# A change to a kernel

A Trainium2 kernel in Tile. Each change is traced through the code before it is run; then its result is given, and at the end why.

## The inputs

From the reference program:

~~~python
D_MODEL = 1024
BATCH = 1
SEQ = 2048
DEPTH = 1
HEAD_DIM = 64
A_Q_HEADS = 8
A_KV_HEADS = 2
A_WINDOW = 128
B_GROUPS = ((128, 1), (512, 4), (2048, 16))
B_HEADS_PER_GROUP = 8
A_WIDTH = A_Q_HEADS * HEAD_DIM
B_WIDTH = B_HEADS_PER_GROUP * HEAD_DIM
N_BRANCHES = 2
N_BUCKETS = 32
MAX_DISTANCE = 1024
REL_HEADS = A_Q_HEADS + len(B_GROUPS) * B_HEADS_PER_GROUP
PROJ_SIZES = (A_WIDTH, A_KV_HEADS * HEAD_DIM, A_KV_HEADS * HEAD_DIM,
              len(B_GROUPS) * B_WIDTH, len(B_GROUPS) * B_WIDTH, len(B_GROUPS) * B_WIDTH,
              A_WIDTH, B_WIDTH, N_BRANCHES * D_MODEL)
IN_WIDTH = sum(PROJ_SIZES)
EPS = 1e-6
NEG_INF = -1e30
kernel_name = "hybrid_gated_window_dilated_attention_block"
_drawn_inputs = setup_inputs
def setup_inputs(seed: int = 0) -> dict:
    key = jax.random.key(seed)
    ks = jax.random.split(key, 16)
    f32 = jnp.float32
    x = jax.random.normal(ks[0], (BATCH, SEQ, D_MODEL), f32)
    norm_gain = 1.0 + 0.02 * jax.random.normal(ks[1], (DEPTH, D_MODEL), f32)
    w_in = jax.random.normal(ks[2], (DEPTH, D_MODEL, IN_WIDTH), f32) * D_MODEL ** -0.5
    q_norm_a = 1.0 + 0.02 * jax.random.normal(ks[3], (DEPTH, HEAD_DIM), f32)
    k_norm_a = 1.0 + 0.02 * jax.random.normal(ks[4], (DEPTH, HEAD_DIM), f32)
    q_norm_b = 1.0 + 0.02 * jax.random.normal(ks[5], (DEPTH, HEAD_DIM), f32)
    k_norm_b = 1.0 + 0.02 * jax.random.normal(ks[6], (DEPTH, HEAD_DIM), f32)
    sink_a = 0.5 * jax.random.normal(ks[7], (DEPTH, A_Q_HEADS), f32)
    rel_bias = 0.5 * jax.random.normal(ks[8], (N_BUCKETS, REL_HEADS), f32)
    w_branch_a = jax.random.normal(ks[9], (DEPTH, A_WIDTH, D_MODEL), f32) * A_WIDTH ** -0.5
    w_branch_b = jax.random.normal(ks[10], (DEPTH, B_WIDTH, D_MODEL), f32) * B_WIDTH ** -0.5
    b_merge = 0.1 * jax.random.normal(ks[11], (DEPTH, N_BRANCHES, D_MODEL), f32)
    w_out = jax.random.normal(ks[12], (DEPTH, D_MODEL, D_MODEL), f32) * D_MODEL ** -0.5
    return {"x": x, "norm_gain": norm_gain, "w_in": w_in, "q_norm_a": q_norm_a,
            "k_norm_a": k_norm_a, "q_norm_b": q_norm_b, "k_norm_b": k_norm_b,
            "sink_a": sink_a, "rel_bias": rel_bias, "w_branch_a": w_branch_a,
            "w_branch_b": w_branch_b, "b_merge": b_merge, "w_out": w_out}
def setup_inputs(seed=0):
    import zlib
    import numpy as np
    out = dict(_drawn_inputs(seed))
    spreads = {}
    factors = {'norm_gain': 8.0,
     'q_norm_a': 8.0,
     'k_norm_a': 8.0,
     'q_norm_b': 8.0,
     'k_norm_b': 8.0,
     'sink_a': 8.0,
     'rel_bias': 3.027,
     'b_merge': 8.0}
    for name, (base, spread) in spreads.items():
        noise = np.random.default_rng([zlib.crc32(name.encode()), seed]).standard_normal(out[name].shape)
        drawn = base * np.exp(spread * noise) if base else spread * noise
        out[name] = jnp.asarray(drawn.astype(out[name].dtype))
    for name, factor in factors.items():
        out[name] = (out[name] * factor).astype(out[name].dtype)
    return out
~~~

## The kernel

This version passes the check below. Parts that the changes do not touch are left out, as marked.

~~~python
from contextlib import ExitStack
import heapq
import numpy as np
import concourse.bass as bass
import concourse.tile as tile
from concourse import mybir
from concourse.masks import make_identity
F32 = mybir.dt.float32
F16 = mybir.dt.float16
I32 = mybir.dt.int32
U16 = mybir.dt.uint16
BF16 = mybir.dt.bfloat16
AF = mybir.ActivationFunctionType
OP = mybir.AluOpType
AX = mybir.AxisListType
PSUM = bass.MemoryType.PSUM
DRAM = bass.MemoryType.DRAM
S = 2048
D = 1024
NT = S // 128
NCH = D // 128
HD = 64
EPS = 1e-6
DIL = (1, 4, 16)
QKE = 2.0 ** -22
PSC = 2.0 ** 14
VSC = 2.0 ** -20
SX = 2.0 ** 10
SE = S + 256
DCS = (3, 1, 5, 0, 4, 2, 7)
NG = 6
KP = 13
def unit_order():
    us = [("A", 0, 0)]
    for p in range(4):
        us.append(("B", p, 1))
        if p == 0:
            us.append(("A", 1, 0))
        us.append(("B", p, 2))
        us.append(("B", p, 0))
    return us
UNITS = unit_order()
NU = len(UNITS)
NPAIR = 8 * NU
EVAC = (0.015, 0.025, 0.099)
NORM = (0.028, 0.136, 0.32, 0.626, 0.744, 0.904, 0.962, 1.033, 1.118)
LS = 2.887
LAGS = {'A': (-0.21, 0.002, 0.019, 0.144, 0.276, 0.337, 0.417), 'B': (-0.156, -0.001, 0.042, 0.169, 0.19, 0.379, 0.525)}
LV = {'A': 1.111, 'B': 1.829}
OUT = 0.007
B_LAST = 0.763
DRAIN = 0.8
A_MERGE = (0.085, 0.258, 0.51, 0.671, 1.503, 0.761)
B_MERGE = (-0.037, 0.133, 0.333, 0.507, 0.665, 1.053)
Y_PART = (-0.097, 0.483, 0.709, 0.893, 0.943)
Y_DMA = (-0.097, 0.45, 0.55, 1.05, 1.13, 1.2, 1.25)
Y_MAX_DMA = (0.026, 1.4, 1.45)
GATE = (-0.123, -0.064, 0.329)
W_STEP = (0.4, 0.465, 1.9, 0.445, 4.197, 0.146, 0.342)
W_MAX = (3.762, 3.892)
G_PREP = (5.907, 6.882, 7.102, 7.671, 7.712, 7.812, 7.942)
N_PREP = (6.3, 7.15, 7.753)
B_GAP = (0.4, 0.138, 0.231)
Y_FREE = 0.15
G_LATE = {6: 0.2, 9: 0.2, 7: 0.2}
Y_MAX = (0.026, 0.815, 0.839)
Y_MAX_A = (0.026, 1.9, 1.95)
X_LOAD = (15.23, 15.24, 18.98, 18.99, 23.61, 30.1, 23.62, 30.09, 30.58, 30.56, 30.55, 30.57, 33.96, 32.57, 32.55, 34.01)
X_SQ = (18.89, 18.9, 18.99, 19, 24.3, 30.11, 24.51, 30.24, 30.89, 30.62, 30.62, 30.62, 37.13, 44.55, 39.37, 40.39)
X_GROUPS = {(0,): (19.24, 19.72, False), (1,): (19.75, 19.76, False), (2, 3): (19.9, 20.54, False), (4, 5, 6, 7): (30.37, 30.48, False), (8, 9, 10, 11): (30.9, 33.71, False), (12, 13, 14, 15): (44.56, 44.57, False)}
X_PE = {0: (19.73, 'DVE', 19.74, 21.64, 21.65, 19.74, 19.88, 23.62), 1: (19.86, 'DVE', 19.87, 19.88, 21.57, 19.87, 20.18, 23.03), 2: (22.35, 'POOL', 24.76, 25.84, 26.01, 23.48, 25.57, 26.5), 3: (22.91, 'DVE', 23.58, 26.05, 27.83, 24.49, 26.48, 26.92), 4: (30.49, 'DVE', 32.46, 34.41, 34.42, 30.51, 31.01, 32.55), 5: (30.61, 'DVE', 33.39, 33.47, 38.01, 32.03, 32.32, 34.66), 6: (30.49, 'DVE', 34.23, 35.31, 36.43, 37.5, 37.74, 39.35), 7: (30.49, 'DVE', 30.88, 30.89, 31.06, 31.89, 32.12, 35.04), 10: (36.95, 'POOL', 41.96, 45.01, 49.86, 38.74, 45.56, 45.57), 13: (44.58, 'POOL', 50.78, 53.44, 61.29, 48.12, 64.82, 66.98)}
X_DMA = {8: (37.42, 37.43, 43.39, 43.4), 9: (36.06, 36.07, 39.46, 46.11), 11: (34.85, 36.01, 38.39, 38.4), 12: (45.91, 47.44, 48.36, 51.17), 14: (48.63, 56.1, 63.34, 63.35), 15: (46.56, 62.9, 60.99, 62.9)}
X_GN = 18.97
X_G = {0: [(18.9, 19.5), (18.98, 19.51), (18.99, 19.52), 20.36, 21.01, (22.18, 21.66), (24.66, 24.75)], 1: [(22.79, 23.6), (24.47, 23.69), (24.48, 24.31), 24.64, 24.67, (25.93, 25.62), (26.36, 26.13)], 2: [(34.02, 34.03), (37.02, 41.25), (44.25, 45.42), 47.43, 64.83, (67.54, 81.0), (67.55, 81.01)]}
X_W = {'ld': [32.56, 33.99, 33.97, 33.98], 'wg': [37.1, 37.13, 48.78, 36.57], 'ws': [47.23, 63.91, 63.05, 53.79], 'wsum': 66.92, 'wp': 67.32, 'wh': [71.31, 71.02, 67.33, 67.96], 'wl': [74.9, 77.74, 79.0, 70.09]}
X_BANK = {(0, 0): 's', (0, 1): 's', (1, 0): 's', (1, 1): 'pv', (2, 1): 'pv', (3, 0): 's', (3, 1): 'pv', (2, 0): 's', (4, 1): 's', (7, 0): 'pv', (7, 1): 'pv', (5, 1): 's', (4, 0): 's', (5, 0): 'pv', (6, 0): 's', (6, 1): 's', (10, 1): 's', (10, 0): 'pv', (13, 1): 's', (13, 0): 'pv'}
X_MM = ((24.96, 0, 0, (0,)), (26.37, 1, 0, (0,)), (28.74, 0, 0, (1,)), (34.42, 1, 0, (1,)), (40.35, 0, 1, (0, 1)), (40.36, 1, 1, (0, 1)), (53.58, 0, 2, (0, 1)), (63.4, 1, 2, (0, 1)), (73.93, 0, 3, (0, 1)), (74.84, 1, 3, (0, 1)))
X_EV = {(0, 0): (33.0, 34.18), (0, 1): (35.07, 38.26), (1, 0): (45.63, 45.64), (1, 1): (55.06, 62.89), (2, 0): (66.33, 66.34), (2, 1): (65.75, 65.76), (3, 0): (77.45, 77.47), (3, 1): (77.29, 86.83)}
X_WARM = ((6.01, 46), (19.8, 14), (20.47, 25))
X_END = (68.1, 71.1, 75.1)
X_TH = 1.2
X_SC = (0.25, 0.25, 0.25, 0.0625)
# ... lines 83 to 92 stand in the diff
T_S = (2.0, 11.0, 0.819, 2.05, 0.75, 1.5, 0.716, 1.3, 0.8, 0.842)
T_H = (11.881, 8.872)
T_GATE = (0.1, 0.008, 0.513, 0.944, 0.964)
T_W = (0.3, 5.5, 1.1, 7.875, 1.443, 16.788, 17.5, 19.246, 0.415, 1.228)
T_WS = (0.0, 2.6, 0.0, 0.035, 0.4)
T_B = (20.026, 6.501, 2.11, 1.274)
T_C = (0.178, 0.1, 0.75, 1.065, 1.676, 0.1, 0.156, 1.343)
T_A = (7.888, 0.23, 2.0, 1.777, 2.465)
T_M = (42.0, 12.0, 2.0, 2.0, 1.0, 1.0)
T_OUT = (0.1, 0.1, 1.431, 2.0)
FILLS = ((2, None, (2, 2, 4, 5)), (3, 0, (8, 9, 10, 12)), (4, 1, (17, 18, 20, 21)), (5, 2, (24, 25, 26, 28)), (6, 4, (40, 41, 42, 44)), (9, 7, (64, 65, 66, 68)), (7, 10, (88, 89, 90, 92)), (8, 13, (116, 116, 118, 118)))
XT_BUFS = 14
RING = 576
KQ_COPY = 0.45
V_SLOTS = 12
PT_BUFS = 4
N_BIAS_A = 384
N_BIAS_B = 256
def block_kernel(tc, x, w_units, w_gate, w_mrg, w_brn, w_out, w_bra, gain, qkg, sink, bias_a, bias_b, b_merge, out):
    nc = tc.nc
    V = nc.vector
    A = nc.scalar
    G = nc.gpsimd
    T = nc.tensor
    es = ExitStack()
    cst = es.enter_context(tc.tile_pool(name="cst", bufs=1))
    xs = ExitStack()
    xp = xs.enter_context(tc.tile_pool(name="xp", bufs=1, side="right"))
    wp = es.enter_context(tc.tile_pool(name="wp", bufs=2))
    us = es.enter_context(tc.tile_pool(name="us", bufs=1))
    pj_p = es.enter_context(tc.tile_pool(name="pj", bufs=2, space=PSUM))
    main = ExitStack()
    sm = main.enter_context(tc.tile_pool(name="sm", bufs=2))
    ubuf = us.tile([128, 192], F32, name="ubuf")
    ucount = [0]
    def ucol():
        ucount[0] += 1
        return ubuf[:, ucount[0] - 1:ucount[0]]
    dr = es.enter_context(tc.tile_pool(name="dr", bufs=1, space=DRAM))
    done = set()
    idf = cst.tile([128, 128], F32, name="idf")
    make_identity(nc, idf[:])
    ones = cst.tile([128, 128], F32, name="ones")
    V.memset(ones[:], 1.0)
    XH = xp.tile([128, NCH, SE], F16, name="XH")
    XL = xp.tile([128, NCH, SE], F16, name="XL")
    gn = cst.tile([128, NCH], F32, name="gn")
    def pow2(mx, name):
        m = sm.tile([128, 1], F32, name="pw_m")
        V.tensor_scalar(m[:], mx, 2.0 ** -14, None, OP.max)
        p = sm.tile([128, 1], F32, name="pw_p")
        V.tensor_scalar(p[:].bitcast(I32), m[:].bitcast(I32), 0x7F800000, None, OP.bitwise_and)
        r = sm.tile([128, 1], F32, name="pw_r")
        V.reciprocal(r[:], p[:])
        s = ucol()
        inv = ucol()
        V.tensor_scalar(s[:], r[:], 2.0 ** 14, None, OP.mult)
        V.tensor_scalar(inv[:], p[:], 2.0 ** -14, None, OP.mult)
        return s, inv
    wtiles, wgs, ws16 = {}, {}, {}
    def raw_tile():
        return wp.tile([128, NCH, 384], F32, name="wraw", bufs=1)
    def w_load(u, parts=(0, 1, 2, 3)):
        if u not in wtiles:
            wtiles[u] = [raw_tile()]
        raw = wtiles[u][0]
        src, n = (w_units[u], 384) if u < NU else (w_mrg[u - NU], 256)
        for i in parts:
            nc.sync.dma_start(out=raw[:, 2 * i:2 * i + 2, :n], in_=src[:, 2 * i:2 * i + 2, :])
    def gains(raw, c0, n):
        v = raw[:, c0:c0 + 2, :n]
        G.tensor_tensor(v, v, gn[:, c0:c0 + 2].unsqueeze(2).to_broadcast([128, 2, n]), OP.mult)
    def w_gain(u, i):
        if u < NU:
            return
        gains(wtiles[u][0], 2 * i, 384 if u < NU else 256)
    held = [False, True]
    def top_halves(v):
        return v.bitcast(BF16).rearrange("p (n k) -> p k n", k=2)[:, 1, :]
    def norm_sum(sq, n=4):
        if held[0]:
            return None
        held[0] = held[1]
        ps = norm_bank[0]()
        T.matmul(ps[:, 0:n], lhsT=top_halves(ones[:]), rhs=top_halves(sq), start=True, stop=True)
        return ps[:, 0:n]
    def norm_pow(ps):
        held[0] = False
        m = sm.tile([128, 1], F32, name="wm1")
        V.tensor_reduce(m[:], ps, AX.X, OP.add)
        V.tensor_scalar(m[:], m[:], 2.0 ** -28, None, OP.max)
# ... lines 184 to 287 left out
    gp = main.enter_context(tc.tile_pool(name="gp", bufs=1))
    s_p = main.enter_context(tc.tile_pool(name="sp", bufs=3, space=PSUM))
    pt_p = main.enter_context(tc.tile_pool(name="pt", bufs=1, space=PSUM))
    norm_bank = [lambda: pt_p.tile([128, 512], F32, name="pt")]
    pv_p = main.enter_context(tc.tile_pool(name="pv", bufs=2, space=PSUM))
    order = ExitStack()
    order.enter_context(tc.manual_schedule())
# ... lines 295 to 352 left out
    def g_step(c, q):
# ... lines 354 to 356 left out
        ps = pj_p.tile([128, 512], F32, name="pj")
# ... lines 358 to 380 left out
    def until(t):
        while heap and heap[0][0] <= t:
            now[0], _, f, args = heapq.heappop(heap)
            f(*args)
    def chain(steps):
        steps = sorted(steps, key=lambda e: e[0])
        done = [0]
        def go(k):
            if done[0] < k or steps[k][1](*steps[k][2:]) is False:
# ... lines 390 to 392 left out
        for k, e in enumerate(steps):
            at(e[0], go, k)
    st = ExitStack()
    sp0 = st.enter_context(tc.tile_pool(name="sp0", bufs=1))
# ... lines 397 to 475 left out
    def warm(n):
        ps = pj_p.tile([128, 512], F32, name="pj")
        v = ones[:].bitcast(F16)
        for _ in range(n):
# ... lines 480 to 488 left out
    for t, (b, engine, *steps) in X_PE.items():
        at(b, x_scale, t, engine)
        for k, d in enumerate(steps):
# ... lines 492 to 516 left out
    banks = {}
    for pos, c, q, halves in X_MM:
        until(pos)
        if (c, q) not in banks:
            banks[c, q] = pj_p.tile([128, 512], F32, name="pj")
        ps = banks[c, q]
# ... lines 523 to 535 left out
    st.close()
    wk = main.enter_context(tc.tile_pool(name="wk", bufs=2, reuse_waits="tile"))
    bp = main.enter_context(tc.tile_pool(name="bp", bufs=1, reuse_waits="tile"))
# ... lines 539 to 598 left out
    class Pair:
# ... lines 600 to 603 left out
        def matmuls(self, i):
            un, (r, c) = self.un, self.subsets[i]
            self.ps[i] = ps = pj_p.tile([128, 512], F32, name="pj")
# ... lines 607 to 614 left out
        def plan(self, e):
            for i in range(2):
                for d, f in zip(EVAC, (self.evac_qk, self.v_hi, self.v_lo)):
                    at(e[i] + d, f, i)
            steps = (self.square, self.stats, self.newton, self.scale, self.gain, self.hi, self.lo, self.swap, self.turn)
            for d, f in zip(NORM, steps):
# ... lines 621 to 685 left out
        def edge(self, r, c, o):
# ... lines 687 to 693 left out
            else:
                first = wk.tile([128, 6, 64], F16, name="kq0", bufs=1)
                A.activation(first[:], ring[:, :, o:o + 64], AF.Copy)
                un.kq[r, un.n] = first, 0
            if c and c + 4 == un.n:
                A.activation(ring[:, :un.nq, o + 512:o + 576], un.kq[r, un.n][0][:, :un.nq, :], AF.Copy)
    class Item:
        def __init__(self, un, r, i, h0):
# ... lines 702 to 717 left out
            self.W = sum(b - a for _, a, b in self.keys)
            self.width = 128 * len(cs)
        def plan(self, s):
            un = self.un
            steps = (self.room, self.logits, self.maxima, self.exps, self.hi, self.lo, self.turn)
            for d, f in zip(LAGS[un.kind], steps):
# ... lines 724 to 737 left out
        def logits(self):
# ... lines 739 to 748 left out
            if un.kind == "A":
                self.sv = [s_p.tile([128, 512], F32, name="s")[:, :self.W] for _ in range(2)]
# ... lines 751 to 837 left out
    class YPart:
# ... lines 839 to 844 left out
        def plan(self, t):
            if t > NPAIR + 1 or self.chunk < 4 and self.q % 2:
                end = Y_PART[3]
                steps = list(zip(Y_PART, (self.load, self.turn, self.gate, self.top, self.store)))
            else:
                end = Y_DMA[5]
                steps = list(zip(Y_DMA, (self.load, self.halves, self.turn_halves, self.join, self.gate, self.top, self.store)))
            steps = [(t + d, f) for d, f in steps]
            if self.q == 3:
                steps += [(t + end + d, f) for d, f in zip(Y_MAX if t > NPAIR + 1 else Y_MAX_A if self.chunk < 4 else Y_MAX_DMA, (self.max1, self.max2, self.max3))]
            chain(steps)
# ... lines 856 to 897 left out
    def a_merge(t, un, za, q):
# ... lines 899 to 920 left out
        for d, f in zip(A_MERGE, (exponents, exps, factors)):
# ... lines 922 to 924 left out
    def b_merge_q(t, un, zz, q):
# ... lines 926 to 957 left out
        for d, f in zip(B_MERGE, (collect, exponents, exps, factors, products, sums)):
# ... lines 959 to 979 left out
    def mg_step(q, k):
        ps = pj_p.tile([128, 512], F32, name="pj")
# ... lines 982 to 984 left out
    for u in range(NU + 1):
        t = 8 * u
        steps = [(t + W_STEP[0] + B_GAP[0] * i, w_load, u + 1, (i,)) for i in range(4)]
        for i in range(4):
            steps += [(t + W_STEP[2] - W_STEP[6] + W_STEP[3] * i, w_gain, u + 1, i),
# ... lines 990 to 992 left out
        chain(steps + [(t + d, f, u + 1) for d, f in zip(W_MAX, (w_sum, w_pow))])
    for c, u, slots in FILLS:
# ... lines 995 to 1002 left out
        chain([(t + G_PREP[1] + .1 * i, g_gain, c, i) for i in range(2)]
              + [(t + d, f, c) for d, f in zip(G_PREP[2:6] + (G_PREP[6] + G_LATE.get(c, 0),), (g_square, g_sum, g_pow, g_hi, g_lo))])
    for k in range(8):
        u = 3 + k
        t = 8 * u
        if all(w != u for _, w, _ in FILLS):
# ... lines 1009 to 1016 left out
    def x_sums(ts, p, c):
        v1, v2, v3, v4 = (sx[:, i].rearrange("p a b -> p (a b)").bitcast(F32) for i in range(4))
        def whole(o, ch, tok):
            tok += 512 * p
            V.tensor_tensor(o, XH[:, ch, tok:tok + 512], XL[:, ch, tok:tok + 512], OP.add)
        def hi(v, i):
            A.activation(sx[:, 4 + i % 3, 0], v, AF.Copy, scale=X_SC[i])
        def lo(v, i):
            V.scalar_tensor_tensor(sx[:, 4 + i % 3, 1], v, X_SC[i], sx[:, 4 + i % 3, 0], OP.mult, OP.subtract)
            at(now[0] + X_SUM[1], store, i)
        def store(i):
            nc.sync.dma_start(out=xsd[p][:, i, c], in_=sx[:, 4 + i % 3])
            done.add(("xs", p, i, c))
        steps = ((whole, v1, c, 1024), (whole, v2, c + 4, 1024), (V.tensor_tensor, v2, v1, v2, OP.add), (hi, v2, 0),
                 (whole, v3, c, 0), (V.tensor_tensor, v1, v3, v1, OP.subtract), (lo, v2, 0), (hi, v1, 2),
                 (V.tensor_tensor, v3, v2, v3, OP.subtract), (hi, v3, 1), (whole, v4, c + 4, 0), (lo, v1, 2),
                 (V.tensor_tensor, v4, v4, v3, OP.subtract), (lo, v3, 1), (hi, v4, 3), (lo, v4, 3))
        for k, (f, *args) in enumerate(steps):
            at(ts[k], f, *args)
    def spread(n, parts):
        total = sum(b - a for a, b in parts)
        out = []
        for k in range(n):
            d = total * k / n
            for a, b in parts:
                if d < b - a:
                    out.append(a + d)
                    break
                d -= b - a
        return out
    def xs_early():
        for o, p, i, c, n in ((0, 0, 1, 0, 4), (4, 1, 2, 2, 2), (6, 1, 0, 3, 1)):
            assert all(("xs", p, i, c + k) in done for k in range(n))
            nc.sync.dma_start(out=sx[:, o:o + n], in_=xsd[p][:, i, c:c + n])
    at(X_SUM[2], xs_early)
    times = spread(128, X_SUM[0])
    for k in range(8):
        x_sums(times[16 * k:16 * k + 16], k // 4, k % 4)
    un, nxt = None, 0.0
    t = 0
    while t < NPAIR or heap or any(k >= t for k in fill):
        u, j = divmod(t, 8)
        steps = [(f, args) for f, *args in fill.pop(t, [])]
        if u < NU:
            if j == 0:
                un = Unit(u)
                at(t + .02, un.bias_load)
                at(t + .6, un.scales)
                at(t + .9, un.bias_scale)
            subs = [divmod(2 * j + i, un.n) for i in range(2)]
            pair = Pair(un, subs)
            e = [t + 3.9 / (7.8 + 5.2 * len(steps)), t + 7.8 / (7.8 + 5.2 * len(steps))]
            pair.plan(e)
            new = [(r, b) for r, c in subs for b in ([c - 1] if c else []) + ([c] if c == un.n - 1 else [])]
            items = [Item(un, r, b, h0) for r, b in new for h0 in ((0, 2) if un.kind == "A" else (0,))]
            for it in items:
                step = .25 if un.kind == "A" else .5
                nxt = max(nxt, t + LS)
                it.plan(nxt)
                nxt += step
            streams = [(e[0] - t, pair.matmuls, 0, None), (e[1] - e[0], pair.matmuls, 1, None)]
        else:
            streams = []
        streams += [(5.2 / (7.8 * (u < NU) + 5.2 * len(steps)), f, None, args) for f, args in steps]
        pos = t
        for share, f, i, args in streams:
            until(pos)
            if args is None:
                mm, after = f(i), ()
            else:
                mm, after = f(*args)
            for k, m in enumerate(mm):
                until(pos + share * k / len(mm))
                m()
            pos += share
            for k, a in enumerate(after):
                at(pos + GATE[k], a)
        until(t + .999)
        if t == NPAIR - 2:
            V.tensor_scalar(imh[:], wtiles[NU][2][:], 0.5 / SX, None, OP.mult)
        t += 1
    main.close()
    sm = es.enter_context(tc.tile_pool(name="sms", bufs=2))
    fin = ExitStack()
    ps_p = fin.enter_context(tc.tile_pool(name="fps", bufs=6, space=PSUM))
    taken = [0]
    def bank():
        taken[0] += 1
        return (pj_p if taken[0] % 8 in (0, 7) else ps_p).tile([128, 512], F32, name="pj" if taken[0] % 8 in (0, 7) else "fps")
    held[1] = False
    norm_bank[0] = bank
    wtp = fin.enter_context(tc.tile_pool(name="wt", bufs=1))
    wt = [wtp.tile([128, 7, 4, 512], F16, name=f"wt{k}") for k in range(2)]
    f1s = ExitStack()
    y0 = f1s.enter_context(tc.tile_pool(name="y0", bufs=1))
    yq = f1s.enter_context(tc.tile_pool(name="yq", bufs=4))
    f1 = ExitStack()
    fg = f1.enter_context(tc.tile_pool(name="f1", bufs=2))
    (sa, ia), (sb, ib), (so, io) = (scales[k] for k in "abo")
    clock = [0.0]
    def job(us, mm):
        until(clock[0])
        for k, m in enumerate(mm):
            until(clock[0] + us * k / len(mm))
            m()
        clock[0] += us
        return clock[0]
    fifo = {}
    def turn(name, bufs, *keys):
        f = fifo.setdefault(name, [])
        assert len(f) < bufs or all(k in done for k in f[-bufs]), (name, f[-bufs:])
        f.append(keys)
    def y_tile(pool, c, q, *keys):
        turn("yq" if pool is yq else "yg", 4 if pool is yq else 5, *keys)
        v = pool.tile([128, 512], F32, name={yq: "yq"}.get(pool, "yg"))[:]
        nc.sync.dma_start(out=v, in_=ytd[c][:, 512 * q:512 * q + 512])
        return v
    def y_part(tl, t, q, home, pool, *free):
        v = {}
        def load(c):
            v[c] = y_tile(pool, c, q, ("y", c, q))
        def hi(c):
            if c == 4:
                assert all(k in done for k in free), q
                YB[q] = home()
            A.activation(YB[q][:, 0, c - 4, :], v[c], AF.Copy, scale=ys[c][:])
        def lo(c):
            V.scalar_tensor_tensor(YB[q][:, 1, c - 4, :], v[c], ys[c][:], YB[q][:, 0, c - 4, :], OP.mult, OP.subtract)
            done.add(("y", c, q))
        for c in range(4, 8):
            at(tl + .001 * c, load, c)
            at(t + T_Y[1] * (c - 4), hi, c)
            at(t + T_Y[1] * (c - 4) + T_Y[0], lo, c)
    def y_blocks(tl, t, qp, i, pool):
        v, d = [], T_Y[2 + 2 * qp if i == 0 else 3]
        def load():
            if pool is not None:
                v.extend(y_tile(pool, i + 2 * k, q, *(("ya", qp, i, b) for b in range(7))) for k in range(2) for q in (qp, qp + 2))
                return
            assert all(("ur", k) in done for k in range(len(T_U) - 1)) and (qp == 0 or all(("ya", 0, 1, b) in done for b in range(7)))
            for n, (k, q) in enumerate((k, q) for k in range(2) for q in (qp, qp + 2)):
                v.append(rawb[:, n, :])
                nc.sync.dma_start(out=v[n], in_=ytd[i + 2 * k][:, 512 * q:512 * q + 512])
        def begin():
            assert all(("gs", NG - 1, p, S1 if i else S3) in done for p in range(2)) if qp else \
                len(units) == len(T_U) and all(("u", k) in done for k, (z, j) in enumerate(units) if (z == "o") == (i == 0))
            b11, b12, b21, b22 = v
            sub = {0: [(b11, b12, b11)], 1: [(b12, b22, b12), (b22, b22, b11)], 2: [(b21, b21, b22)]}
            for n, (b, x) in enumerate(((B11, b11), (B22, b22), (B21, b21), (T1, b11), (T3, b12), (T2, b22), (N4, b21))):
                hi, lo = split(*(w[:, b, 2 * qp + i, :] for w in wt), x, yas)
                at(t + d * n, hi)
                at(t + d * n + T_B[3], lambda lo=lo, b=b: (lo(), done.add(("ya", qp, i, b))))
                for o in sub.get(n, ()):
                    at(t + d * n + T_B[3] + .05, lambda o=o: V.tensor_tensor(*o, OP.subtract))
        at(tl, load)
        at(t - .001, begin)
    rho, invb = [ucol() for _ in range(8)], []
    bnd, inv_m, rmx, i_o, so4, yas = (ucol() for _ in range(6))
    def tail_scales():
        def tt(*a):
            V.tensor_tensor(*(v[:] for v in a[:-1]), a[-1])
        for k, (s, inv) in enumerate(((sa, ia), (sb, ib))):
            mi, rm, iv = ucol(), ucol(), ucol()
            for c in range(3):
                tt(mi, mi if c else yi[4 * k], yi[4 * k + c + 1], OP.max)
                yield
            V.reciprocal(rm[:], mi[:])
            yield
            if k == 0:
                V.tensor_scalar(yas[:], rm[:], 0.25, None, OP.mult)
                V.tensor_scalar(rho[0][:], s[:], 0.25, None, OP.mult)
            tt(rm, rm, s, OP.mult)
            tt(iv, mi, inv, OP.mult)
            yield
# ... lines 1191 to 1205 left out
    def run(steps):
        if next(steps, run) is not run:
            at(now[0] + T_R[1], run, steps)
# ... lines 1209 to 1218 left out
    def u_load(kind, j):
        assert all(("ur", k) in done for k in range(min(len(units), len(T_U) - 2)))
        units.append((kind, j))
        if len(units) == len(T_U):
            for _ in range(4):
                turn("yq", 4, ("ur", len(T_U) - 1))
            ub[j] = [yq.tile([128, 512], F32, name="yq")[:] for _ in range(4)]
# ... lines 1226 to 1230 left out
    def u_blocks(t0, kind, j):
        def first(f):
            def g():
                n = units.index((kind, j))
                assert all(("u", k) in done for k in range(n) if (units[k][0] == "o") == (kind == "o")) and ("ur", n - 1 if kind == "o" and n < len(T_U) - 1 else n - 2) in done or n < 2
# ... lines 1236 to 1275 left out
        for i, (b, v) in enumerate(sq):
            hi, lo = split(view(wt[0], b), view(wt[1], b), v, scale)
            at(t0 + T_B[2] * i, first(hi) if i == 0 else hi)
# ... lines 1279 to 1288 left out
        assert all((n, j) in done for n in ("wa", "wb"))
# ... lines 1290 to 1300 left out
    def prep(t, u):
        d = t + T_WS[u - NU - 2]
# ... lines 1303 to 1321 left out
            if i == 1:
                v = s2[:, k]
            elif i == 3:
                v = (XH, XL)[k][:, :4, 1024 + 512 * p:1536 + 512 * p]
            else:
                v = wt[k][:, 4 * p:4 * p + n, 2 if i else 3, :]
            nc.sync.dma_start(out=v, in_=xsd[p][:, i, :n if i != 1 else 4, k])
    def xblock(b, c, p):
        if b in sidx:
            return xsum(p, sidx[b], c)
        o = 512 * p + (1024 if b == A22 else 0)
        return [X[:, c + (0 if b == A11 else 4), o:o + 512] for X in (XH, XL)]
    tw = {}
    def w_sums(t, n):
        u = NU + 1 + n
        def begin():
            raw, s, inv, wh, wl = wtiles[u]
            q4, q16 = ucol(), ws16[u]
            V.tensor_scalar(q4[:], s[:], 0.25, None, OP.mult)
            if n < 4:
                for _ in range(2):
                    turn("yq", 4, ("gg", n, 0), ("gg", n, 1))
                t2 = [yq.tile([128, 512], F32, name="yq")[:].bitcast(F16).rearrange("p (b c d) -> p b c d", b=2, c=4) for _ in range(2)]
            else:
                o = S + 128 * (n - 4)
                t2 = [X[:, :, o:o + 128].rearrange("p (b c) d -> p b c d", b=2) for X in (XH, XL)]
            b11, b12, b21, b22 = (raw[:, 4 * i:4 * i + 4, 128 * j:128 * j + 128] for i in range(2) for j in range(2))
            o1, o3, o2, o4 = b11, b12, b22, b21
            for k, (b, o, x, y) in enumerate(((T1, o1, b12, b11), (T3, o3, b22, b12), (T2, o2, b22, o1), (N4, o4, b21, o2))):
                h, l = ([w[:, 4 * k:4 * k + 4, 256:384] for w in (wh, wl)] if k < 2 else [t2[i][:, k - 2] for i in range(2)])
                tw[n, b] = h, l
                q = q16 if b == N4 else q4
                def low(h=h, l=l, o=o, b=b, q=q):
                    V.scalar_tensor_tensor(l, o, q[:], h, OP.mult, OP.subtract)
                    done.add(("tw", n, b))
                at(now[0] + T_S[3] * k, lambda o=o, x=x, y=y: V.tensor_tensor(o, x, y, OP.subtract))
                at(now[0] + T_S[3] * k + T_S[4], lambda h=h, o=o, q=q: A.activation(h, o, AF.Copy, scale=q[:]))
                at(now[0] + T_S[3] * k + T_S[5], low)
        at(t, begin)
    def gate_group(n, p):
        dc, u = DCS[n + 1], NU + 1 + n
        raw, s, inv, wh, wl = wtiles[u]
        if n not in ims:
            ims[n] = ucol()
            V.tensor_scalar(ims[n][:], inv[:], 8.0 / SX, None, OP.mult)
        def tile_(z):
            return fg.tile([128, 512], F32, name="f" + z)[:]
        def weight(bl, ch):
            if bl in (T1, T2, T3, N4):
                assert ("tw", n, bl) in done, (n, bl)
                return [w[:, ch, :] for w in tw[n, bl]]
            assert ("w", u) in done
            i, j = {B11: (0, 0), B21: (4, 0), B22: (4, 1)}[bl]
            return [w[:, i + ch, 128 * j:128 * j + 128] for w in (wh, wl)]
        def products(ps, x, bl, first):
            mm = []
            for ch in range(4):
                for k, w in ((0, 0), (1, 0), (0, 1)):
                    i = len(mm)
                    mm.append(lambda ch=ch, k=k, w=w, i=i: T.matmul(
                        ps[:], lhsT=weight(bl, ch)[w], rhs=xblock(x, ch, p)[k], start=(first and i == 0), stop=(i == 11), skip_group_check=not first))
            return mm
        def gate(o, v, k, q, late):
            at(now[0] + late, lambda: A.activation(o, v, AF.Tanh, bias=bmh[:, 8 * k + dc:8 * k + dc + 1], scale=ims[n][:]))
            at(now[0] + late + T_S[6], lambda: nc.sync.dma_start(out=mgd[2 * dc + k][:, 512 * (q + p):512 * (q + p) + 512], in_=o))
        v = {}
        def copy(o, ps):
            v[o] = tile_(o)
            A.activation(v[o], ps[:], AF.Copy)
        def plus(o, k, q, ps):
            if o == "a":
                V.scalar_tensor_tensor(v[o], ps[:], 0.0625, v[o], OP.mult, OP.add)
            else:
                V.tensor_tensor(v[o], ps[:], v[o], OP.add)
            gate(v[o], v[o], k, q, T_S[8])
        banks = {}
        steps = [("x", A11, B11, lambda ps: copy("a", ps)), ("y", S1, T1, None), ("x", S2, T2, lambda ps: copy("c", ps)),
                 ("z", A12, B21, lambda ps: plus("a", 0, 0, ps)),
                 ("x", S3, T3, lambda ps: (copy("d", ps), at(now[0] + T_S[9], plus, "d", 1, 2, banks["y"]))),
                 ("x", A22, N4, lambda ps: gate(tile_("g"), ps[:], 0, 2, 0)), ("y", S4, B22, lambda ps: plus("c", 1, 0, ps))]
        if n == 0:
            steps[1:5] = [steps[3], steps[2], ("x", S3, T3, lambda ps: copy("d", ps)),
                          ("y", S1, T1, lambda ps: plus("d", 1, 2, ps))]
        if n == NG - 1:
            steps = [steps[k] for k in (1, 0, 2, 4, 3, 6, 5)]
        last = steps[-1][1]
        for z, x, bl, f in steps:
            first = z not in banks
            if first:
                banks[z] = bank()
            ps = banks[z]
            e = job(2.6, products(ps, x, bl, first))
            done.update((("gs", n, p, x), ("gg" if x == last else "", n, p)))
            if f:
                at(e + T_GATE[0], f, ps)
            yield
    t = t0 = clock[0]
    rawb = y0.tile([128, 4, 512], F32, name="Y00")
    s2 = y0.tile([128, 2, 4, 512], F16, name="Y01")
    for i, p, d in T_X:
        at(t + d, xs_load, p, i)
    at(t + 2, lambda: V.tensor_scalar(so4[:], so[:], 0.25, None, OP.mult))
    at(t + T_R[0], run, tail_scales())
    for n, b, d in T_P:
        w_sums(t + d, n)
        if n:
            prep(t + b, NU + 1 + n)
    end = 0
    for kind, j, b, d in T_U:
        b = b if (kind, j) == T_U[-1][:2] else max(b, end)
        end = d + T_B[2] * (3 if kind == "b" else 6) + T_B[3] + .02
        at(t + b, u_load, kind, j)
        at(t + d - .001, u_blocks, t + d, kind, j)
    YB = {}
    for k in range(2):
        at(t + T_SET[k], set_load, 0, k)
    end = 0
    for k, (qp, i) in enumerate(((0, 1), (0, 0), (1, 1))):
# ... lines 1440 to 1448 stand in the diff
    f2b = f1s.enter_context(tc.tile_pool(name="f2b", bufs=2))
    rs = ExitStack()
    f2 = rs.enter_context(tc.tile_pool(name="f2", bufs=2, side="right"))
    rs2 = ExitStack()
    yg = rs2.enter_context(tc.tile_pool(name="yg", bufs=5, side="right"))
    gates, kept = {}, {}
    def a_blocks(t0, ch, qp):
        a11, a21, a12, a22 = kept[ch, qp], kept[ch, qp + 2], kept[ch + 4, qp], kept[ch + 4, qp + 2]
        turn("ms", 1, *(("lo", qp, ch, b) for b in range(7)))
        t = f2.tile([128, 512], F32, name="ms", bufs=1)[:]
        def store(mm, b):
            nc.sync.dma_start(out=mtd[qp][:, b, ch].rearrange("p g k t -> p (g k t)"),
                              in_=mm[:].rearrange("p g k t -> p (g k t)"))
            done.add(("m", qp, ch, b))
        def put(b, v):
            turn("mm", 5, ("m", qp, ch, b))
            mm = f2.tile([128, 4, 2, 128], F16, name="mm", bufs=5)
            hi, lo = split(mm[:, :, 0, :], mm[:, :, 1, :], v.rearrange("p (g t) -> p g t", g=4), inv_m)
            hi()
            yield
            lo()
            done.add(("lo", qp, ch, b))
            at(now[0] + T_A[4], store, mm, b)
            yield
        V.tensor_tensor(t, a21, a22, OP.add)
        V.tensor_tensor(a21, a11, a21, OP.subtract)
        after = {0: (a11, t, a11, OP.subtract), 2: (a12, a12, a11, OP.subtract)}
        for i, (b, v) in enumerate(((A11, a11), (A22, a22), (A12, a12), (S1, t), (S3, a21), (S2, a11), (S4, a12))):
            b0 = t0 + T_A[1] + T_A[2] * i
            def begin(i=i, b=b, v=v, b0=b0):
                p = put(b, v)
                next(p)
                at(b0 + T_A[3], next, p)
                if i in after:
                    o, x, y, op = after[i]
                    at(b0 + T_A[3] + .05, lambda: V.tensor_tensor(o, x, y, op))
            at(b0, begin)
    def m_load(pool, g, bufs):
        assert all(("m", g // 4, ch, b) in done for ch in range(4) for b in range(7))
        ms[g] = pool.tile([128, 7, 4, 2, 128], F16, name="M", bufs=bufs)
        def part(b):
            nc.sync.dma_start(out=ms[g][:, b], in_=mtd[g // 4][:, b, :, g % 4])
        for i, b in enumerate((A11, S1, S2, S3, A12, S4, A22)):
            at(now[0] + T_M[5] * i, part, b)
    def gate_load(dc, q, k):
        turn(("kp", "fg1")[k], (KP, 3)[k], *([("mg", dc, q)] if k else [("lo", q % 2, dc % 4, b) for b in range(7)]))
        gates[dc, q, k] = g = (f2.tile([128, 512], F32, name="kp", bufs=KP) if k == 0 else
                               f2b.tile([128, 512], F32, name="fg1", bufs=3))
        nc.sync.dma_start(out=g[:], in_=mgd[2 * dc + k][:, 512 * q:512 * q + 512])
    left = {}
    def product(dc, q, k, src):
        g = gates[dc, q, k]
        V.scalar_tensor_tensor(g[:], g[:], 1.0, src, OP.add, OP.mult)
        done.add(("g", dc, q, k))
        if ("g", dc, q, 1 - k) in done:
            at(now[0] + T_GATE[2], merge, dc, q)
    def merge(dc, q):
        m = gates[dc, q, 0]
        G.tensor_tensor(m[:], m[:], gates[dc, q, 1][:], OP.add)
        kept[dc, q] = m[:]
        done.add(("mg", dc, q))
        p = dc % 4, q % 2
        left[p] = left.get(p, 0) + 1
        if left[p] == 4:
            at(now[0] + T_A[0], a_blocks, now[0] + T_A[0], *p)
    def b_list(ps, j, e, q):
        assert all(("y", c, q) in done for c in range(4, 8))
        return [lambda ch=ch, w=w, k=k, i=i: T.matmul(
            ps[:], lhsT=sets[j // 2, w](7 + ch)[:, 256 * e + 128 * (j % 2):256 * e + 128 * (j % 2) + 128], rhs=YB[q][:, k, ch, :], start=(ch == 0 and i == 0), stop=(ch == 3 and i == 2))
            for ch in range(4) for i, (w, k) in enumerate(((0, 0), (0, 1), (1, 0)))]
    def a_list(ps, j, qp, a, b, first):
        assert all(("ya", qp, i, b) in done for i in range(2))
        return [lambda ch=ch, w=w, k=k, i=i: T.matmul(
            ps[:], lhsT=sets[j // 2, w](a)[:, 256 * ch + 128 * (j % 2):256 * ch + 128 * (j % 2) + 128], rhs=wt[k][:, b, 2 * qp + ch, :], start=(first and ch == 0 and i == 0), stop=(ch == 1 and i == 2), skip_group_check=not first)
            for ch in range(2) for i, (w, k) in enumerate(((0, 0), (0, 1), (1, 0)))]
    quads = [(qp, j) for qp in range(2) for j in range(4)]
    plain = [(j, e, q) for qp, j in quads for q in (qp, qp + 2) for e in range(2)]
    steps, nb = [], 0
    for n in range(8):
        for z in "15b62b7b4" if n == 0 else "15pb62b7b4b" if n < 7 else "15pb62b7b43bb":
            steps.append(("3", n - 1) if z == "p" else (z, n) if z != "b" else (z, nb))
# ... lines 1530 to 1532 left out
    for z, n in steps:
# ... lines 1534 to 1544 left out
    for k in range(2):
        at(t + T_SET[2 + k], set_load, 1, k)
    y_blocks(t + T_YA[3][0], t + T_YA[3][1], 1, 0, yg)
    banks, sv = {}, {}
# ... lines 1549 to 1555 left out
    for z, n in steps:
        if z == "b":
            j, e, q = plain[n]
            ps = bank()
# ... lines 1560 to 1562 left out
            if n in (11, 15):
                q = 1 if n == 11 else 3
                y_part(clock[0] + T_YB[q][0], clock[0] + T_YB[q][1], q, lambda v=f"Y0{q // 2}": y0.tile([128, 2, 4, 512], F16, name=v), yq, ("pl", n + 2 if n == 11 else n))
# ... lines 1566 to 1569 left out
        first = z in "125"
        if first:
            banks[name, n] = bank()
        ps = banks[name, n]
        end = job(1.3, a_list(ps, j, qp, a, b, first))
# ... lines 1575 to 1578 left out
        elif z == "7":
            at(end + T_C[3], plus, "7", n, banks["y", n], j + 4, qp + 2)
        elif z == "4":
            at(end + T_C[5], product, j + 4, qp, 0, ps[:])
        elif z == "3":
# ... lines 1584 to 1588 left out
            if n == 3:
                until(clock[0])
                rs2.close()
                mp_ = rs.enter_context(tc.tile_pool(name="mp", bufs=1, side="right"))
# ... lines 1593 to 1595 left out
    f1s.close()
    f3 = fin.enter_context(tc.tile_pool(name="f3", bufs=2))
# ... lines 1598 to 1612 left out
    def group(g):
# ... lines 1614 to 1637 left out
        for x1, x2, f in later:
            if g == 7 and x2 == N4:
                for h in range(2):
                    ps = bank()
                    at(job(1.3, product_list(ps, x1, x2, ms[g], slice(256 * h, 256 * h + 256))) + .01, last, h, ps[:, :256])
                continue
            ps = bank()
# ... lines 1645 to 1654 left out
    order.close()
    rs.close()
    fin.close()
    es.close()
# ... lines 1659 to 1701 left out
def kernel(**inputs):
# ... lines 1703 to 1706 left out
    for name, a in zip(_INS, _layout(**{k: np.asarray(v) for k, v in inputs.items()})):
        a = np.ascontiguousarray(a)
        arrays[f"in_{name}_dram"] = a
        args.append(nc.dram_tensor(f"in_{name}_dram", a.shape, mybir.dt.from_np(a.dtype), kind="ExternalInput").ap())
    args.append(nc.dram_tensor("out_0_dram", (S, D), F32, kind="ExternalOutput").ap())
# ... lines 1712 to 1715 left out
~~~

## The check

Each version is built for the chip and then run in the instruction-level simulator with its race detector on. The run must end, and the outputs must be finite and agree with the reference within bounds. A version can fail by a data race, a semaphore race, a deadlock, NaN or inf, wrong values, a read of memory that it has not written, or a refusal by the build. The simulator fills memory that was never written with NaN and refuses most reads of bytes that still belong to an earlier tile. Tile gives a tile its slot at its first write; tiles of one tag take their slots in the order in which the code first writes them, while other ready work may be reordered; a deadlock over slots is found when the kernel is built. The race detector takes semaphore waits and drains, with what follows from them, as order. Queue order serves between TensorE's matmuls and transposes, except in the row-tile case below; on another engine it does not order a compute instruction's write after an earlier compute instruction's read, whatever the distance. It also counts as data races, when nothing orders them, two engines on one PSUM bank and 32-partition quadrant, reads included; two matmuls from different row tiles of one tiling mode into one bank and quadrant; and two Pool instructions in which different Q7 cores both read or both write the same 16 partitions, the cores being counted from each operand's start partition. A wait on an engine's compute instruction covers its earlier compute instructions. Most reads of SBUF or PSUM bytes last written under another tensor's name are refused, padding included.

## Change 1, to the kernel above

~~~diff
--- before.py
+++ after.py
@@ -83,10 +83,10 @@
 X_SUM = ((3, 14.5), (19, 33), (48, 60.5), (71.5, 84.5), (97, 108)), 0.35, 109.0
 T_Y = (0.872, 1.3, 1.696, 1.75, 4.0)
 T_P = ((0, 0.0, 0.268), (1, 8.01, 31.042), (2, 35.855, 62.348), (3, 68.255, 93.4), (4, 105.8, 128.184), (5, 139.502, 166.2))
-T_U = (('o', 2, 13.983, 26.516), ('b', 0, 41.0, 46.833), ('o', 3, 55.0, 61.183), ('b', 1, 75.5, 81.0), ('o', 0, 89.5, 95.0), ('a', 0, 110.0, 115.5), ('a', 1, 130.3, 135.5), ('o', 1, 146.2, 154.526))
-T_YA = ((150.3, 167.837), (169.0, 180.0), (181.741, 191.0), (2.614, 12.084))
-T_YB = {0: (192.5, 204.0), 2: (209.0, 215.0), 1: (0.5, 14.266), 3: (0.2, 4.1)}
-T_SET = (184.0, 176.0, 14.0, 7.878)
+T_U = (('o', 2, 13.983, 26.516), ('b', 0, 41.0, 46.833), ('o', 3, 55.0, 61.183), ('b', 1, 75.5, 81.0), ('o', 0, 89.5, 95.0), ('a', 0, 110.0, 115.5), ('a', 1, 130.3, 135.5), ('o', 1, 151.4, 158.0))
+T_YA = ((150.3, 167.837), (172.5, 182.0), (182.5, 193.5), (2.614, 12.084))
+T_YB = {0: (195.0, 206.0), 2: (211.0, 216.5), 1: (0.5, 14.266), 3: (0.2, 4.1)}
+T_SET = (187.4, 176.0, 14.0, 7.878)
 T_OB = (2.4, 0.1)
 T_R = (20.0, 1.2)
 T_X = ((1, 1, 0.0), (2, 0, 0.02), (2, 1, 0.04), (0, 0, 0.06), (0, 1, 4.0), (3, 0, 14.0), (3, 1, 15.818))
@@ -1440,9 +1440,18 @@
         y_blocks(t + T_YA[k][0], t + T_YA[k][1], qp, i, yq if k == 1 else None)
     for q, free in ((0, [("ya", 1, 1, b) for b in range(7)]), (2, [("gs", NG - 1, p, S2) for p in range(2)])):
         y_part(t + T_YB[q][0], t + T_YB[q][1], q, lambda v=f"Y0{q // 2}": y0.tile([128, 2, 4, 512], F16, name=v), yq, *free)
+    pairs = [[gate_group(n, p) for p in range(2)] for n in range(NG)]
+    first = [False] * NG
     for n in range(NG):
-        for _ in zip(gate_group(n, 0), gate_group(n, 1)):
-            pass
+        for k in range(first[n], 7):
+            if 0 < n < NG - 1 and k == 5:
+                first[n + 1] = True
+                for g in pairs[n + 1]:
+                    next(g)
+            for g in pairs[n]:
+                next(g)
+        for g in pairs[n]:
+            next(g, None)
     until(clock[0] + T_GATE[0] + T_S[8] + T_S[6] + .05)
     f1.close()
     xs.close()
~~~

### Trace

1. The diff, hunk by hunk.
 - `T_U`: the last unit ("o", 1) moves from (146.2, 154.526) to (151.4, 158.0). It uses tag `yq` and the `wt` tiles.
 - `T_YA`: entries 1 and 2 become (172.5, 182.0) and (182.5, 193.5).
 - `T_YB`: entries 0 and 2 move 2.5, 2 and 1.5 later. They use `yq` and the `Y00`, `Y01` tiles.
 - `T_SET`: the first set load moves from 184.0 to 187.4.
 - Main loop: all `gate_group` generators are created first. For n = 1..4, the first step of group n+1 is issued (both p) before steps 5 and 6 of group n. This touches PSUM tags `fps` (6 slots) and `pj` (2 slots), `ims`, `wtiles`, `tw` and the `f` tiles.

2. Does the generator loop run the right number of steps? Each group yields seven times. Group 1 has `first[1]` False, so k runs 0..6. Group 2 has `first[2] = True`, so `range(True, 7)` gives six more after the early one. The trailing `next(g, None)` ends the generator. No step is lost or repeated, and p = 0 precedes p = 1 as with `zip`.

3. The job clock. Each step takes 2.6 us per p, so 5.2 per pair. Group 0 runs 0 to 36.4. Group 1 steps 0..4 run 36.4 to 62.4. Group 2 step 0 runs 62.4 to 67.6, then group 1 steps 5 and 6 run 67.6 to 78.0, and group 2 step 1 starts at 78.0. Group 3 step 0 then starts at 98.8, group 4's at 135.2, and group 5's at 171.6.

4. Are the weights ready that early? A group's first `next` unpacks `wtiles[u]` and reads `inv`. `T_P` puts `w_sums` for n = 2 at 62.348, n = 3 at 93.4, n = 4 at 128.184 and n = 5 at 166.2, each before the early step. `w_sums` unpacks the same five values and overwrites `raw`, so the halves must have been cut by then. Group 5 starts with S1 and T1. `low` marks T1 done at 166.2 + `T_S[5]` = 167.7, before 171.6. The line `assert ("tw", n, bl) in done` is met.

5. Does `B11` in the early step read `raw` already overwritten? `weight` returns slices of `wh` and `wl`. `w_sums` writes T1 and T3 into columns 256:384, while B11, B21 and B22 use columns 0:256. These are disjoint.

6. PSUM banks. `bank` sends every allocation with `taken[0] % 8 in (0, 7)` to `pj` and the others to `fps`. A middle group opens x (step 0), y (step 1) and z (step 3), one bank per p. The x bank also takes steps 2, 4 and 5; only A22 at step 5 ends its use, with `gate(tile_("g"), ps[:], 0, 2, 0)` reading it. So x stays live past the new early step. Which slot does the early x get?

7. Numbering the allocations. `taken` starts at 0. Group 0 opens x, z and y for two p: #1 to #6. `norm_sum` calls `norm_bank[0]()`, which is now `bank`, and `held[1] = False` makes each call allocate. The norm for n = 1 must precede `w_sums` at 31.042, since that uses the scale: #7, in `pj`. Group 1's x for p = 0 at 36.4 is #8, also `pj`. Its x for p = 1 is #9, y is #10 and #11, z is #12 and #13. The norm for n = 2 falls after its prep at 35.855 plus load and gain, and before 62.348, so it takes one number there. That brings the count to #14, whatever its exact place in the group.

8. The early step of group 2. At 62.4, x for p = 0 is #15 (15 % 8 = 7), in `pj`. At 65.0, x for p = 1 is #16 (16 % 8 = 0), also `pj`. The two `pj` slots were last given to #7 and #8. #7, a norm result already reduced, is free and goes to #15. #16 needs the slot of #8, or that of #15. #15 is group 2's own open x, which is used until group 2 step 5. #8 is group 1's x for p = 0, whose A22 matmuls and gate read come at 67.6, after #16's first matmul in the code.

9. Can the waiting matmul be passed? The loop is under `tc.manual_schedule()`, so issue follows the code. The Trainium skill's TensorE page says MATMULs start and complete in program order; only weight loads are pulled ahead. #16's first matmul waits for #8's release, which depends on matmuls behind it on TensorE and on the ScalarE gate reading their result. That is a cycle. Slots go out at first write in code order, and #16's write is coded before #8's last accesses.

10. The same point before the change. Group 2's x came at 72.8, after group 1's A22 at step 5, so #16's predecessor in the slot was finished with. The distance from x of one group to the second x of the next is eight allocations (six banks, one norm, one more), exactly one turn of the rotation. The early issue puts that turn inside the live range.

11. Does an unseen bank user shift this away? Lines 1191 to 1205 and 1236 to 1275 are left out; no printed caller of `bank` besides norms and jobs appears in this phase. In the next transition, group 2's x are #15 and #16, both `pj`. y is #17 and #18, then the norm for n = 3 and z take #19 to #21, so group 3's x are #22 and #23, and #23 again needs a `pj` slot held by group 2. With one extra bank earlier, group 2's first x would be #16 and group 3's second x #24, the same conflict. A small shift therefore only moves the collision to a later group.

12. The time constants. `T_U`, `T_YA`, `T_YB` and `T_SET` move loads and splits later. `turn` and the `done` assertions guard the `yq` reuse and the free conditions: the last `u_load` needs `("ur", ...)`, and `y_part` q = 2 needs S2 of group 5, whose steps still end by 218.4 (six groups of 36.4). S2 is step 2 there: after group 4 ends at 187.2, S2 runs third and is done by 197.6, before 216.5. The `y_blocks` begin for (1, 1) at 193.5 needs S1 of group 5, done by 176.8. `set_load` bodies are left out, so nothing is claimed of them.

13. Weighing. The weights, columns and assertions checked on the printed lines hold. The slot cycle at group 2's second x bank is certain if each prep takes one norm bank, which the `norm_bank` and `held` lines show; it recurs at group 3 for small shifts. The forecast is a deadlock over the `pj` slots, found when the kernel is built.

Verdict before the run: it deadlocks (chance of passing: 13 in 100).

### Result

The version deadlocked.

~~~text
DeadlockException: Deadlock detected!
Tile pj_22505 (needed by I-22507, InstMatmult from kernel.py::1381) is waiting for a slot of tag 'pj' (without tag= or offset=, a tile's tag is its name) of pool 'pj' (bufs=2); all of that tag's slots are held by pj_22266, pj_22474.
Tile wraw_22538 (needed by I-22539, InstDMACopy from kernel.py::161) is waiting for a slot of tag 'wraw' (without tag= or offset=, a tile's tag is its name) of pool 'wp' (bufs=1); all of that tag's slots are held by wraw_22259.
If the tiles on a line above must be live at the same time, raise bufs= for their tag or give some of them another tag.
  line 1721, in kernel: with tile.TileContext(nc, schedule_with_timeline_sim=True) as tc:
~~~

## Trying a fix

Step 8 of the trace found it: `pj_22505` fits #16, while `pj_22266` and `pj_22474` fit #8 and #15. `wraw_22538` is likely the next weight load stalled behind that cycle. The trigger is `k == 5`; the early step must follow A22, the last use of x.

~~~diff
--- before.py
+++ after.py
@@ -1445,5 +1445,5 @@
     for n in range(NG):
         for k in range(first[n], 7):
-            if 0 < n < NG - 1 and k == 5:
+            if 0 < n < NG - 1 and k == 6:
                 first[n + 1] = True
                 for g in pairs[n + 1]:
~~~

At 67.6 only group 1's y banks still have matmuls to come; they are in `fps`, so #15 and #16 find the `pj` slots of #7 and #8. With one norm bank per group, later early banks are #22 and #23, #29 and #30, #36 and #37, none behind an open `pj` bank. Group ends stay put, and group 5's S1 is done at 182.0, before 193.5. Left-out assertions, `set_load` above all, remain the risk. Chance of passing: 83 in 100.

The patched version passed the check.

The run confirms that moving the early step to `k == 6` removes the slot cycle; the patched version was not run on a chip. It cures the fault by placing the last matmuls and the gate read of the bank numbered #8 before the first matmul of #16. It gives up part of the change: A22 no longer runs after the next group's first step, only S4 does. One norm bank per group remains a guess at left-out lines. The new time constants had no run of their own.

## Why change 1 failed

When a tile is first written, a slot of its tag must be free, or must be freed by accesses that do not themselves wait for that write, through their engine's queue or through data. Here the count in `bank` chose the tag `pj`, one slot was held by group 2's own open x and the other by group 1's x, whose last matmuls stood behind the new tile's first matmul on TensorE. The rule comes from slots being given at first write and from the issue order. Before the change, a whole group's matmuls were coded ahead of the next group's first step, so one full turn of `bank` was safe.

On a chip. The build stops while the instructions are being ordered, so no program exists and nothing reaches a chip.

The trace in hindsight. The forecast was right. Steps 6 to 9 decided it, and they hold. Step 7 took one norm allocation per prep and its place from left-out lines; the failing run's message and the pass of the patched version agree with it without showing the count. Step 4's "must have been cut by then" was also a guess: the pass is consistent with it. Step 11's shifted case was not run. The trace did not foresee the `wraw` line, which went away together with the cycle.

To carry over. When a step is moved ahead of another group's remaining steps, number every allocation of a shared rotating bank counter, helper calls included, and check that for each moved tile some slot of its tag is free or is freed by accesses that do not wait behind its first write, on the same queue or through data.
